# A change to a kernel

A Trainium2 kernel in Tile for eight cores. Each change is traced through the code before it is run; then its result is given, and at the end why.

## The inputs

From the reference program:

~~~python
D_MODEL = 1024
BATCH = 1
SEQ = 1024
DEPTH = 1
CHUNK = 64
Q_BLOCK = 128
N_HEADS_ATTN = 8
HEAD_DIM = 64
V_HEAD_DIM = 2 * HEAD_DIM
QK_WIDTH = N_HEADS_ATTN * 2 * HEAD_DIM
ATTN_WIDTH = N_HEADS_ATTN * V_HEAD_DIM
POOL_WINDOWS = (2, 4, 8, 16)
N_POOL_GROUPS = len(POOL_WINDOWS)
POOL_WIDTH = D_MODEL
POOL_GROUP_WIDTH = POOL_WIDTH // N_POOL_GROUPS
N_BRANCHES = 2
IN_WIDTH = 2 * QK_WIDTH + ATTN_WIDTH + POOL_WIDTH + N_BRANCHES * D_MODEL
D_FF = 4 * D_MODEL
NUM_BUCKETS = 32
MAX_DISTANCE = 128
NORM_EPS = 1e-6
SUBLN_EPS = 1e-5
NEG_INF = -1e30
kernel_name = "chunk_causal_diffattn_pool_gated_hybrid"
_drawn_inputs = setup_float32
def setup_float32(seed: int = 0) -> dict:
    key = jax.random.key(0)
    ks = jax.random.split(key, 20)
    f32 = jnp.float32
    nrm = lambda k, shape, s: jax.random.normal(k, shape, f32) * s
    return {
        "x": nrm(ks[0], (BATCH, SEQ, D_MODEL), 1.0),
        "ln_mix_g": 1.0 + nrm(ks[1], (DEPTH, D_MODEL), 0.02),
        "w_in": nrm(ks[2], (DEPTH, D_MODEL, IN_WIDTH), D_MODEL ** -0.5),
        "rel_bias_table": nrm(ks[3], (NUM_BUCKETS, N_HEADS_ATTN), 0.5),
        "lambda_q1": nrm(ks[4], (DEPTH, HEAD_DIM), 0.1),
        "lambda_k1": nrm(ks[5], (DEPTH, HEAD_DIM), 0.1),
        "lambda_q2": nrm(ks[6], (DEPTH, HEAD_DIM), 0.1),
        "lambda_k2": nrm(ks[7], (DEPTH, HEAD_DIM), 0.1),
        "subln_g": 1.0 + nrm(ks[8], (DEPTH, V_HEAD_DIM), 0.02),
        "w_proj_attn": nrm(ks[9], (DEPTH, ATTN_WIDTH, D_MODEL), ATTN_WIDTH ** -0.5),
        "w_pool_grp": nrm(ks[10], (DEPTH, N_POOL_GROUPS, POOL_GROUP_WIDTH, POOL_GROUP_WIDTH), POOL_GROUP_WIDTH ** -0.5),
        "pool_scale": 1.0 + nrm(ks[11], (DEPTH, POOL_WIDTH), 0.02),
        "w_proj_pool": nrm(ks[12], (DEPTH, POOL_WIDTH, D_MODEL), POOL_WIDTH ** -0.5),
        "w_out": nrm(ks[13], (DEPTH, D_MODEL, D_MODEL), D_MODEL ** -0.5),
        "ln_mlp_g": 1.0 + nrm(ks[14], (DEPTH, D_MODEL), 0.02),
        "w_mlp_up": nrm(ks[15], (DEPTH, D_MODEL, D_FF), D_MODEL ** -0.5),
        "w_mlp_down": nrm(ks[16], (DEPTH, D_FF, D_MODEL), D_FF ** -0.5),
        "ln_final_g": 1.0 + nrm(ks[17], (D_MODEL,), 0.02),
    }
def setup_float32(seed=0):
    import zlib
    import numpy as np
    out = dict(_drawn_inputs(seed))
    spreads = {}
    factors = {'ln_mix_g': 2.938,
     'lambda_k1': 4.504,
     'lambda_q2': 4.8,
     'subln_g': 53.491,
     'pool_scale': 17.472,
     'ln_mlp_g': 10.74,
     'ln_final_g': 8.198}
    for name, (base, spread) in spreads.items():
        noise = np.random.default_rng([zlib.crc32(name.encode()), seed]).standard_normal(out[name].shape)
        drawn = base * np.exp(spread * noise) if base else spread * noise
        out[name] = __import__('jax').numpy.asarray(drawn.astype(out[name].dtype))
    for name, factor in factors.items():
        out[name] = (out[name] * factor).astype(out[name].dtype)
    return out
def setup_inputs():
    return {k: jnp.asarray(v).astype(jnp.bfloat16) for k, v in setup_float32(0).items()}
~~~

## The kernel

This version passes the check below.

~~~python
import math
import numpy as np
import ml_dtypes
from concourse import mybir, bass
from concourse.libnrt import PhysicalAddress, get_dma_mask_from_physical, logical_to_physical_core_id
from concourse.kernels.custom_comms.operand import DstId, remote_transfer
BF = mybir.dt.bfloat16
F32 = mybir.dt.float32
ALU = mybir.AluOpType
ACTF = mybir.ActivationFunctionType
AX = mybir.AxisListType
GR = [list(range(8))]
P = 128
EPS = 1e-6
SUB_EPS = 1e-5
LAM_INIT = 0.8 - 0.6 * math.exp(-0.3 * 0)
def input_shard_spec():
    c = ("core_a", "core_b", "hbm")
    return {"rel_bias_table": (None, c)}
def _bucket(rel):
    nb, max_exact = 16, 8
    out = []
    for r in rel:
        n = abs(int(r))
        b = nb if r > 0 else 0
        if n < max_exact:
            out.append(b + n)
        else:
            v = np.log(np.float32(n) / np.float32(max_exact)) / np.float32(math.log(128 / max_exact)) * np.float32(nb - max_exact)
            out.append(b + min(max_exact + int(np.float32(v)), nb - 1))
    return out
def _onehot():
    rel = [n - 255 for n in range(384)]
    m = np.zeros((32, 384), np.float32)
    for n, b in enumerate(_bucket(rel)):
        m[b, n] += 1.0
        m[15, n] -= 1.0
    return m
def _band():
    t = np.zeros((8, 128, 4, 128), np.float32)
    tp, tt = np.meshgrid(np.arange(128), np.arange(128), indexing="ij")
    eye = np.eye(128, dtype=np.float32)
    for c in range(8):
        w = (2, 4, 8, 16)[c // 2]
        inside = (tt - tp >= 0) & (tt - tp < w)
        t[c, :, 0] = inside / w - eye
        t[c, :, 1] = (tt + 128 - tp < w) / w
        first = inside / np.minimum(tt + 1, w) - eye
        hi = first.astype(ml_dtypes.bfloat16).astype(np.float32)
        t[c, :, 2] = hi
        t[c, :, 3] = first - hi
    return t.reshape(8 * 128, 512).astype(ml_dtypes.bfloat16)
def _cores(arm):
    lg = arm.logical
    me = lg % 8
    node4 = arm.node_id_4 & 1
    phys = [logical_to_physical_core_id(lg - me + r, node4, trn_type="TRN2") for r in range(8)]
    return me, phys
def _a2a(tc, cc, sem, src, dst):
    for arm in tc.SwitchCoreId([mybir.EngineType.Pool], n=256):
        me, phys = _cores(arm)
        masks = [get_dma_mask_from_physical(phys[me], phys[r]) for r in range(8)]
        taken, tr = 0, []
        for r in sorted(range(8), key=lambda r: bin(masks[r]).count("1")):
            free = masks[r] & ~taken
            eng = [e for e in range(16) if free >> e & 1][:2]
            m = sum(1 << e for e in eng)
            taken |= m
            pa = PhysicalAddress.from_phys(phys[r])
            tr.append(remote_transfer(dst_ids=[DstId(rid=pa.rid, pnc=pa.pnc)], dma_engine_mask=m,
                                      remote_sem=cc.sems[sem].sem, src=src[:, r, :], dst=dst[:, me, :]))
        cc.remote_dma_fused(tr)
    cc.wait_inc(cc.sems[sem], 16, acquire=[dst[:]])
def _send0(tc, cc, sem, src, dst, waits=()):
    for arm in tc.SwitchCoreId([mybir.EngineType.Pool], n=256):
        me, phys = _cores(arm)
        m = get_dma_mask_from_physical(phys[me], phys[0])
        eng = [e for e in range(16) if m >> e & 1][:8]
        pa = PhysicalAddress.from_phys(phys[0])
        cc.remote_dma_fused([remote_transfer(dst_ids=[DstId(rid=pa.rid, pnc=pa.pnc)],
                                             dma_engine_mask=sum(1 << e for e in eng),
                                             remote_sem=cc.sems[sem].sem, src=src, dst=dst(me))])
        if me == 0:
            for k, t in waits:
                cc.wait_inc(cc.sems[k], 64, acquire=[t[:]])
def kernel(tc, ins, outs):
    nc = tc.nc
    out = outs[0]
    V, S, G, T, SP = nc.vector, nc.scalar, nc.gpsimd, nc.tensor, nc.sync
    ident_d = nc.inline_tensor(np.eye(128).astype(ml_dtypes.bfloat16), name="c_ident")
    flip_d = nc.inline_tensor(np.ascontiguousarray(np.eye(128)[::-1]).astype(ml_dtypes.bfloat16), name="c_flip")
    oh_d = nc.inline_tensor(_onehot().astype(ml_dtypes.bfloat16), name="c_onehot")
    band_d = nc.inline_tensor(_band(), name="c_band")
    x_d = ins["x"][0]
    win_d = ins["w_in"][0].rearrange("(k p) (s c) -> p k s c", p=P, s=6)
    with tc.sbuf_pool(name="keep", bufs=1) as kp, \
         tc.sbuf_pool(name="wts", bufs=13) as wp, \
         tc.sbuf_pool(name="work", bufs=2) as wk, \
         tc.psum_pool(name="ps", bufs=2) as pp, \
         nc.allow_non_contiguous_dma(reason="small strided loads"), \
         nc.allow_low_precision(reason="bf16 operands"), \
         tc.manual_schedule():
        early = tc.sbuf_pool(name="early", bufs=1, side="right")
        ep = early.__enter__()
        xt = [ep.tile([P, 1024], BF, name=f"x{i}") for i in range(8)]
        win = [ep.tile([P, 8, P], BF, name=f"win{s}") for s in range(4)]
        wg = ep.tile([P, 8, 256], BF, name="wg")
        ident = kp.tile([P, P], BF, name="ident")
        flip = kp.tile([P, P], BF, name="flip")
        g1 = kp.tile([P, 8], BF, name="g1")
        tab = kp.tile([32, 1], BF, name="tab")
        oh = ep.tile([32, 384], BF, name="oh")
        for i in range(4):
            SP.dma_start(out=xt[i][:], in_=x_d[i * P:(i + 1) * P, :])
        G.dma_start(out=ident[:], in_=ident_d[:, :])
        G.dma_start(out=tab[:], in_=ins["rel_bias_table"][:, :])
        G.dma_start(out=oh[:], in_=oh_d[:, :])
        G.dma_start(out=g1[:], in_=ins["ln_mix_g"][0].rearrange("(k p) -> p k", p=P))
        G.dma_start(out=flip[:], in_=flip_d[:, :])
        pid = SP.partition_id()
        for s in range(3):
            SP.dma_start(out=win[s][:], in_=win_d[:, :, s, bass.ds(pid * P, P)])
        for i in range(4, 8):
            SP.dma_start(out=xt[i][:], in_=x_d[i * P:(i + 1) * P, :])
        warm = kp.tile([P, 512], BF, name="warm")
        V.memset(warm[:], 0.0)
        one = kp.tile([P, 1], F32, name="one")
        V.memset(one[:], 1.0)
        S.activation(out=one[:], in_=one[:], func=ACTF.Exp)
        def heat(n, cols=512):
            wps = pp.tile([P, 512], F32, name="mm")
            for _ in range(n):
                T.matmul(out=wps[:, :cols], lhsT=warm[:, 0:P], rhs=warm[:, :cols], start=True, stop=True)
        heat(8)
        bsb = kp.tile([1, 384], BF, name="bsb")
        hank = kp.tile([P, 256], BF, name="hank")
        bv = bsb[0:1, :]
        hsrc = bass.AP(tensor=bv.tensor, offset=bv.offset, ap=[[bv.ap[0][0], 1], [1, P], [1, 256]])
        def ld_hank():
            bps = pp.tile([P, 384], F32, name="mm")
            T.matmul(out=bps[0:1, :], lhsT=tab[:], rhs=oh[:], start=True, stop=True)
            S.copy(out=bsb[:], in_=bps[0:1, :])
            SP.dma_start(out=hank[:], in_=hsrc)
        mhalf = kp.tile([P, 1], F32, name="mhalf")
        V.memset(mhalf[:], -0.5)
        qz = ep.tile([P, 2, 1024], BF, name="qz")
        V.memset(qz[64:128, 0, :], 0.0)
        V.memset(qz[0:64, 1, :], 0.0)
        hT = ep.tile([P, 8, 1024], BF, name="hT")
        kT = ep.tile([P, 1024], BF, name="kT")
        vt = ep.tile([P, 8, P], BF, name="vt")
        ut = ep.tile([P, 8, P], BF, name="ut")
        ssq = kp.tile([P, 8], F32, name="ssq")
        ms = kp.tile([P, 8], F32, name="ms")
        rs = kp.tile([P, 8], F32, name="rs")
        sqa = wk.tile([P, 1024], BF, name="p0")
        sqv = wk.tile([P, 1024], BF, name="p1")
        def stats(i, act):
            if act:
                S.activation(out=sqa[:], in_=xt[i][:], func=ACTF.Square, accum_out=ssq[:, i:i + 1])
            else:
                V.scalar_tensor_tensor(out=sqv[:], in0=xt[i][:], scalar=1.0, in1=xt[i][:], op0=ALU.mult, op1=ALU.mult, accum_out=ssq[:, i:i + 1])
        def rstd(i):
            V.tensor_scalar(out=ms[:, i:i + 1], in0=ssq[:, i:i + 1], scalar1=1.0 / 1024, scalar2=EPS, op0=ALU.mult, op1=ALU.add)
            G.tensor_tensor(out=rs[:, i:i + 1], in0=ms[:, i:i + 1], in1=mhalf[:], op=ALU.pow)
        def scale_x(i):
            V.tensor_scalar(out=xt[i][:], in0=xt[i][:], scalar1=rs[:, i:i + 1], scalar2=None, op0=ALU.mult)
        def trans(i, act):
            tp = pp.tile([P, 8, P], BF, name="tp")
            for k in range(8):
                T.transpose(out=tp[:, k, :], in_=xt[i][:, k * P:(k + 1) * P], identity=ident[:])
            if act:
                S.copy(out=hT[:, :, i * P:(i + 1) * P], in_=tp[:])
            else:
                V.tensor_copy(out=hT[:, :, i * P:(i + 1) * P], in_=tp[:])
        def fold(eng, w, c):
            eng.tensor_tensor(out=w[:], in0=w[:], in1=g1[:].unsqueeze(2).to_broadcast([P, 8, c]), op=ALU.mult)
        def pj(w, n):
            ps = pp.tile([P, 512], F32, name="mm")
            for k in range(8):
                T.matmul(out=ps[:], lhsT=w[:, k, :], rhs=hT[:, k, n * 512:(n + 1) * 512], start=(k == 0), stop=(k == 7))
            return ps
        def pj_q(n):
            sl = slice(n * 512, (n + 1) * 512)
            ps = pj(win[0], n)
            S.mul(out=qz[0:64, 0, sl], in_=ps[0:64, :], mul=0.125)
            S.mul(out=qz[64:128, 1, sl], in_=ps[64:128, :], mul=0.125)
        def pj_k(n):
            ps = pj(win[1], n)
            S.copy(out=kT[:, n * 512:(n + 1) * 512], in_=ps[:])
        def pj_tok(w, dst, n):
            ps = pp.tile([P, 4, P], F32, name="mm")
            for b in range(4):
                t0 = (n * 4 + b) * P
                for k in range(8):
                    T.matmul(out=ps[:, b, :], lhsT=hT[:, k, t0:t0 + P], rhs=w[:, k, :], start=(k == 0), stop=(k == 7))
            V.tensor_copy(out=dst[:, n * 4:(n + 1) * 4, :], in_=ps[:])
        stats(0, True)
        stats(1, False)
        rstd(0)
        rstd(1)
        scale_x(0)
        stats(2, True)
        scale_x(1)
        stats(3, True)
        rstd(2)
        trans(0, False)
        scale_x(2)
        ld_hank()
        lamv = ep.tile([P, 4, 64], BF, name="lamv")
        for j, n in enumerate(("lambda_q1", "lambda_k1", "lambda_q2", "lambda_k2")):
            SP.dma_start(out=lamv[:, j, :], in_=ins[n][0].partition_broadcast(P))
        gsub = kp.tile([P, 1], BF, name="gsub")
        SP.dma_start(out=gsub[:], in_=ins["subln_g"][0].rearrange("(p o) -> p o", o=1))
        SP.dma_start(out=win[3][:], in_=win_d[:, :, 3, bass.ds(pid * P, P)])
        SP.dma_start(out=wg[:], in_=ins["w_in"][0].rearrange("(k p) c -> p k c", p=P)[:, :, bass.ds(pid * 256 + 4096, 256)])
        band = ep.tile([P, 4, P], BF, name="band")
        SP.dma_start(out=band[:], in_=band_d[bass.ds(pid * P, P), :].rearrange("p (a t) -> p a t", a=4))
        psc = kp.tile([P, 8], BF, name="psc")
        SP.dma_start(out=psc[:], in_=ins["pool_scale"][0].rearrange("(k p) -> p k", p=P))
        gm = kp.tile([P, 8], BF, name="gm")
        SP.dma_start(out=gm[:], in_=ins["ln_mlp_g"][0].rearrange("(k p) -> p k", p=P))
        wgrp = kp.tile([P, 4, 2, 256], BF, name="wgrp")
        SP.dma_start(out=wgrp[:], in_=ins["w_pool_grp"][0].rearrange("g (h p) d -> p g h d", p=P))
        xo = kp.tile([P, 1024], BF, name="xo")
        SP.dma_start(out=xo[:], in_=x_d[bass.ds(pid * P, P), :])
        gf = kp.tile([P, 1024], BF, name="gf")
        SP.dma_start(out=gf[:], in_=ins["ln_final_g"][:].partition_broadcast(P))
        def ld_cols(ap, j):
            return ap.rearrange("(k p) c -> p k c", p=P)[:, :, j * 512:(j + 1) * 512], [8, 512]
        def ld_rows(ap, j):
            return ap.rearrange("(k p) c -> p k c", p=P)[:, j * 4:(j + 1) * 4, :], [4, 1024]
        views = ([ld_cols(ins["w_proj_pool"][0], j) for j in range(2)] + [ld_cols(ins["w_proj_attn"][0], j) for j in range(2)]
                 + [ld_cols(ins["w_out"][0], j) for j in range(2)] + [ld_cols(ins["w_mlp_up"][0], j) for j in range(8)]
                 + [ld_rows(ins["w_mlp_down"][0], j) for j in range(8)])
        big = []
        def load(upto):
            first = len(big)
            for view, shape in views[first:upto]:
                t = wp.tile([P] + shape, BF, name="big")
                if first and len(big) == first:
                    G.memset(t[:, 0, 0:2], 0.0)
                SP.dma_start(out=t[:], in_=view)
                big.append(t)
        load(5)
        rstd(3)
        trans(1, True)
        scale_x(3)
        trans(2, False)
        trans(3, True)
        fold(G, win[0], P)
        fold(V, win[1], P)
        fold(G, win[2], P)
        stats(4, True)
        stats(5, False)
        pj_q(0)
        stats(6, True)
        stats(7, False)
        rstd(4)
        rstd(5)
        scale_x(4)
        scale_x(5)
        rstd(6)
        rstd(7)
        scale_x(6)
        scale_x(7)
        pj_k(0)
        pj_tok(win[2], vt, 0)
        trans(4, False)
        trans(5, True)
        trans(6, False)
        trans(7, True)
        fold(G, win[3], P)
        fold(G, wg, 256)
        lt = ep.tile([P, 64], F32, name="lt")
        ls = kp.tile([P, 2], F32, name="ls")
        for j in range(2):
            V.scalar_tensor_tensor(out=lt[:], in0=lamv[:, 2 * j, :], scalar=1.0, in1=lamv[:, 2 * j + 1, :], op0=ALU.mult, op1=ALU.mult, accum_out=ls[:, j:j + 1])
        le = kp.tile([P, 2], F32, name="le")
        S.activation(out=le[:], in_=ls[:], func=ACTF.Exp)
        nlam = kp.tile([P, 1], F32, name="nlam")
        V.scalar_tensor_tensor(out=nlam[:], in0=le[:, 1:2], scalar=-LAM_INIT, in1=le[:, 0:1], op0=ALU.add, op1=ALU.subtract)
        gsubf = kp.tile([P, 1], F32, name="gsubf")
        V.tensor_scalar(out=gsubf[:], in0=gsub[:], scalar1=1.0 - LAM_INIT, scalar2=None, op0=ALU.mult)
        V.memset(hank[64:128, 192:256], -1e30)
        srcz = kp.tile([P, 8, P], BF, name="srcz")
        dstz = kp.tile([P, 8, P], BF, name="dstz")
        srcg = kp.tile([P, 8, 256], BF, name="srcg")
        dstg = kp.tile([P, 8, 256], BF, name="dstg")
        oT = kp.tile([P, 8, P], BF, name="oT")
        def half_T(w, n, evac):
            box = []
            def u0():
                box.append(pp.tile([P, 512], F32, name="mm"))
                for k in range(4):
                    T.matmul(out=box[0][:], lhsT=w[:, k, :], rhs=hT[:, k, n * 512:(n + 1) * 512], start=(k == 0), stop=False)
            def u1():
                for k in range(4, 8):
                    T.matmul(out=box[0][:], lhsT=w[:, k, :], rhs=hT[:, k, n * 512:(n + 1) * 512], start=False, stop=(k == 7))
                return lambda: evac(box[0], n)
            return [u0, u1]
        def half_tok(w, dst, n):
            box = []
            def part(b0):
                for b in (b0, b0 + 1):
                    t0 = (n * 4 + b) * P
                    for k in range(8):
                        T.matmul(out=box[0][:, b, :], lhsT=hT[:, k, t0:t0 + P], rhs=w[:, k, :], start=(k == 0), stop=(k == 7))
            def u0():
                box.append(pp.tile([P, 4, P], F32, name="mm"))
                part(0)
            def u1():
                part(2)
                return lambda: V.tensor_copy(out=dst[:, n * 4:(n + 1) * 4, :], in_=box[0][:])
            return [u0, u1]
        def ev_q(ps, n):
            sl = slice(n * 512, (n + 1) * 512)
            S.mul(out=qz[0:64, 0, sl], in_=ps[0:64, :], mul=0.125)
            S.mul(out=qz[64:128, 1, sl], in_=ps[64:128, :], mul=0.125)
        def ev_k(ps, n):
            S.copy(out=kT[:, n * 512:(n + 1) * 512], in_=ps[:])
        def ev_g(j):
            def ev(ps, n):
                S.activation(out=srcg[:, n * 4:(n + 1) * 4, j * P:(j + 1) * P], in_=ps[:].rearrange("p (b t) -> p b t", t=P), func=ACTF.Tanh, scale=0.5)
            return ev
        def pj_z(n):
            def u():
                ps = pp.tile([P, 4, P], F32, name="mm")
                for b in range(4):
                    t = n * 4 + b
                    mats = [(t, 2), (t, 3)] if t == 0 else [(t, 0), (t - 1, 1)]
                    for e, (tb, m) in enumerate(mats):
                        T.matmul(out=ps[:, b, :], lhsT=ut[:, tb, :], rhs=band[:, m, :], start=(e == 0), stop=(e == 1))
                return lambda: V.tensor_copy(out=srcz[:, n * 4:(n + 1) * 4, :], in_=ps[:])
            return [u]
        zz = kp.tile([P, 8, P], BF, name="zz")
        def grp(h):
            def u():
                ps = pp.tile([P, 4, P], F32, name="mm")
                for q in range(4):
                    g, d = 2 * h + q // 2, q % 2
                    for e in range(2):
                        T.matmul(out=ps[:, q, :], lhsT=wgrp[:, g, e, d * P:(d + 1) * P], rhs=dstz[:, 2 * g + e, :], start=(e == 0), stop=(e == 1))
                return lambda: V.tensor_tensor(out=zz[:, 4 * h:4 * h + 4, :], in0=ps[:], in1=psc[:, 4 * h:4 * h + 4].unsqueeze(2).to_broadcast([P, 4, P]), op=ALU.mult)
            return [u]
        def gated(dst, h, ps, r0):
            V.scalar_tensor_tensor(out=dst.rearrange("p (a j) t -> p a (j t)", j=2), in0=dstg[:, r0 + 2 * h:r0 + 2 + 2 * h, :], scalar=1.0,
                                   in1=ps[:].rearrange("p (a j) t -> p a (j t)", j=2), op0=ALU.add, op1=ALU.mult)
        def proj_half(w, rhs, ps):
            for b in range(4):
                for k in range(8):
                    T.matmul(out=ps[:, b, :], lhsT=w[:, k, b * P:(b + 1) * P], rhs=rhs[:, k, :], start=(k == 0), stop=(k == 7))
        oR = kp.tile([P, 8, P], BF, name="oR")
        coll = tc.collective(replica_groups=GR, shared_outs=[dstz[:], dstg[:], oR[:]], sems=3)
        cc = coll.__enter__()
        st = {}
        def qk(i, c):
            L = (i + 1) * P
            if c == 0:
                st[i] = dict(nm=wk.tile([P, 2], F32, name="nm"), l=wk.tile([P, 2], F32, name="lsum"), p=[None, None])
            s = st[i]
            sp = pp.tile([P, 1024], F32, name="S")
            b0 = max(0, (i - 1) * P)
            for n0 in range(0, L, 512):
                n1 = min(n0 + 512, L)
                lo, hi = max(n0, b0), n1
                has_b = hi > lo
                T.matmul(out=sp[:, n0:n1], lhsT=qz[:, c, i * P:(i + 1) * P], rhs=kT[:, n0:n1], start=True, stop=not has_b)
                if has_b:
                    h0 = lo - (i - 1) * P
                    T.matmul(out=sp[:, lo:hi], lhsT=flip[:], rhs=hank[:, h0:h0 + hi - lo], start=False, stop=True)
            V.tensor_reduce(out=s["nm"][:, c:c + 1], in_=sp[:, :L], op=ALU.max, axis=AX.X, negate=True)
            s["p"][c] = pt = wk.tile([P, 1024], BF, name=f"p{c}")
            def ex():
                S.activation(out=pt[:, :L], in_=sp[:, :L], func=ACTF.Exp, bias=s["nm"][:, c:c + 1], accum_out=s["l"][:, c:c + 1])
            return ex
        def combine(i):
            s, L = st[i], (i + 1) * P
            r1 = wk.tile([P, 1], F32, name="r1")
            V.reciprocal(out=r1[:], in_=s["l"][:, 1:2])
            sc = wk.tile([P, 1], F32, name="sc")
            V.scalar_tensor_tensor(out=sc[:], in0=r1[:], scalar=nlam[:], in1=s["l"][:, 0:1], op0=ALU.mult, op1=ALU.mult)
            s["a"] = at = wk.tile([P, 1024], BF, name="at")
            V.scalar_tensor_tensor(out=at[:, :L], in0=s["p"][1][:, :L], scalar=sc[:], in1=s["p"][0][:, :L], op0=ALU.mult, op1=ALU.add)
        def turn(i):
            s = st[i]
            tp = pp.tile([P, 8, P], BF, name="tp")
            for j in range(i + 1):
                T.transpose(out=tp[:, j, :], in_=s["a"][:, j * P:(j + 1) * P], identity=ident[:])
            s["aT"] = aT = wk.tile([P, 8, P], BF, name="aT")
            S.copy(out=aT[:, :i + 1, :], in_=tp[:, :i + 1, :])
        def pv(i):
            s = st[i]
            op = pp.tile([P, P], F32, name="tp")
            for j in range(i + 1):
                T.matmul(out=op[:], lhsT=s["aT"][:, j, :], rhs=vt[:, j, :], start=(j == 0), stop=(j == i))
            oss = wk.tile([P, 1], F32, name="oss")
            oj = wk.tile([P, P], BF, name="oj")
            S.activation(out=oj[:], in_=op[:], func=ACTF.Square, accum_out=oss[:])
            e2 = wk.tile([P, 1], F32, name="e2")
            V.tensor_scalar(out=e2[:], in0=s["l"][:, 0:1], scalar1=s["l"][:, 0:1], scalar2=SUB_EPS, op0=ALU.mult, op1=ALU.mult)
            om = wk.tile([P, 1], F32, name="om")
            V.scalar_tensor_tensor(out=om[:], in0=oss[:], scalar=1.0 / P, in1=e2[:], op0=ALU.mult, op1=ALU.add)
            orr = wk.tile([P, 1], F32, name="orr")
            G.tensor_tensor(out=orr[:], in0=om[:], in1=mhalf[:], op=ALU.pow)
            s["op"], s["orr"] = op, orr
        def onorm(i):
            s = st[i]
            s["on"] = on = wk.tile([P, P], BF, name="on")
            V.tensor_scalar(out=on[:], in0=s["op"][:], scalar1=s["orr"][:], scalar2=None, op0=ALU.mult)
        def oturn(i):
            s = st[i]
            tp2 = pp.tile([P, P], BF, name="tp")
            T.transpose(out=tp2[:], in_=s["on"][:], identity=ident[:])
            S.mul(out=oT[:, i, :], in_=tp2[:], mul=gsubf[:])
        units = (half_T(win[0], 1, ev_q) + half_T(win[1], 1, ev_k) + half_tok(win[2], vt, 1) + half_tok(win[3], ut, 0) + half_tok(win[3], ut, 1)
                 + pj_z(0) + pj_z(1) + half_T(wg[:, :, 0:P], 0, ev_g(0)) + half_T(wg[:, :, 0:P], 1, ev_g(0))
                 + half_T(wg[:, :, P:2 * P], 0, ev_g(1)) + half_T(wg[:, :, P:2 * P], 1, ev_g(1)))
        plan = {0: (2, 1), 1: (2, 1), 2: (2, 1), 3: (2, 1), 7: (2, 1), 6: (2, 1), 5: (2, 0), 4: (0, 0)}
        def fill(n):
            ev = []
            for _ in range(n):
                e = units.pop(0)()
                if e:
                    ev.append(e)
            return ev
        order = (0, 1, 2, 3, 7, 6, 5, 4)
        qk(0, 0)()
        qk(0, 1)()
        for pos, i in enumerate(order):
            n = order[pos + 1] if pos < 7 else None
            if n is not None:
                qk(n, 0)()
            ev = fill(plan[i][0])
            if pos > 0:
                onorm(order[pos - 1])
                oturn(order[pos - 1])
            combine(i)
            for e in ev:
                e()
            if i == 7:
                _a2a(tc, cc, 0, srcz, dstz)
                load(8)
            if i == 4:
                _a2a(tc, cc, 1, srcg, dstg)
                load(10)
            ex1 = qk(n, 1) if n is not None else None
            turn(i)
            if ex1:
                ex1()
            ev = fill(plan[i][1])
            if i == 4:
                ev = [f() for f in grp(0) + grp(1)]
            for e in ev:
                e()
            pv(i)
        early.__exit__(None, None, None)
        lpool = tc.sbuf_pool(name="late", bufs=1, side="right", reuse_waits="tile")
        lp = lpool.__enter__()
        m1 = lp.tile([P, 8, P], F32, name="m1")
        for h in range(2):
            ps = pp.tile([P, 4, P], F32, name="mm")
            proj_half(big[h], zz, ps)
            if h == 0:
                onorm(4)
                oturn(4)
                _a2a(tc, cc, 2, oT, oR)
                coll.__exit__(None, None, None)
                load(22)
            gated(m1[:, 4 * h:4 * h + 4, :], h, ps, 4)
        m2 = lp.tile([P, 8, P], F32, name="m2")
        mT = lp.tile([P, 8, P], BF, name="mT")
        for h in range(2):
            hs = slice(4 * h, 4 * h + 4)
            ps = pp.tile([P, 4, P], F32, name="mm")
            proj_half(big[2 + h], oR, ps)
            gated(m2[:, hs, :], h, ps, 0)
            V.tensor_tensor(out=mT[:, hs, :], in0=m2[:, hs, :], in1=m1[:, hs, :], op=ALU.add)
        x2 = lp.tile([P, 1024], F32, name="x2")
        x2b = lp.tile([P, 1024], BF, name="x2b")
        ss2 = kp.tile([P, 2], F32, name="ss2")
        h2T = lp.tile([P, 8, P], BF, name="h2T")
        sj = lp.tile([P, 1024], BF, name="sj")
        xp = [pp.tile([P, 512], F32, name="S") for _ in range(2)]
        for h in range(2):
            for k in range(4):
                T.matmul(out=xp[h][:], lhsT=mT[:, k, :], rhs=big[4 + h][:, k, :], start=(k == 0), stop=False)
        for h in range(2):
            for k in range(4, 8):
                T.matmul(out=xp[h][:], lhsT=mT[:, k, :], rhs=big[4 + h][:, k, :], start=False, stop=(k == 7))
        for h in range(2):
            hs = slice(h * 512, (h + 1) * 512)
            V.scalar_tensor_tensor(out=x2b[:, hs], in0=xp[h][:], scalar=0.5, in1=xo[:, hs], op0=ALU.mult, op1=ALU.add)
        for h in range(2):
            tp = pp.tile([P, 4, P], BF, name="tp")
            for k in range(4):
                T.transpose(out=tp[:, k, :], in_=x2b[:, (4 * h + k) * P:(4 * h + k + 1) * P], identity=ident[:])
            V.tensor_tensor(out=h2T[:, 4 * h:4 * h + 4, :], in0=tp[:], in1=gm[:, 4 * h:4 * h + 4].unsqueeze(2).to_broadcast([P, 4, P]), op=ALU.mult)
        for h in range(2):
            hs = slice(h * 512, (h + 1) * 512)
            V.scalar_tensor_tensor(out=x2[:, hs], in0=xp[h][:], scalar=0.5, in1=xo[:, hs], op0=ALU.mult, op1=ALU.add)
        actT = lp.tile([P, 32, P], BF, name="actT")
        def up(f, ps, k0, k1):
            for b in range(4):
                for k in range(k0, k1):
                    T.matmul(out=ps[:, b, :], lhsT=big[6 + f][:, k, b * P:(b + 1) * P], rhs=h2T[:, k, :], start=(k == 0 and b == 0), stop=(k == 7), skip_group_check=True)
        def act(f, ps):
            rl = wk.tile([P, 4, P], F32, name="p0")
            S.activation(out=rl[:], in_=ps[:], func=ACTF.Relu)
            V.tensor_tensor(out=actT[:, f * 4:f * 4 + 4, :], in0=rl[:], in1=rl[:], op=ALU.mult)
        ups = [pp.tile([P, 4, P], F32, name="mm") for _ in range(2)]
        for f in range(2):
            up(f, ups[f], 0, 4)
        for f in range(2):
            up(f, ups[f], 4, 8)
            act(f, ups[f])
        for h in range(2):
            hs = slice(h * 512, (h + 1) * 512)
            S.activation(out=sj[:, hs], in_=x2[:, hs], func=ACTF.Square, accum_out=ss2[:, h:h + 1])
        sm = kp.tile([P, 1], F32, name="sm")
        V.tensor_tensor(out=sm[:], in0=ss2[:, 0:1], in1=ss2[:, 1:2], op=ALU.add)
        sm2 = kp.tile([P, 1], F32, name="sm2")
        V.tensor_scalar(out=sm2[:], in0=sm[:], scalar1=1.0 / 1024, scalar2=EPS, op0=ALU.mult, op1=ALU.add)
        r2 = kp.tile([P, 1], F32, name="r2")
        V.reciprocal(out=r2[:], in_=sm2[:])
        for f in range(2, 8):
            ps = pp.tile([P, 4, P], F32, name="mm")
            up(f, ps, 0, 8)
            act(f, ps)
        fin = lp.tile([P, 2, 8, 512], BF, name="fin")
        G.memset(fin[:], 0.0)
        rr = lp.tile([P, 8, 1], F32, name="rr")
        G.memset(rr[:], 0.0)
        yd = [pp.tile([P, 512], F32, name="S") for _ in range(2)]
        def down(fb, h):
            T.matmul(out=yd[h][:], lhsT=actT[:, fb, :], rhs=big[14 + fb // 4][:, fb % 4, h * 512:(h + 1) * 512], start=(fb == 0), stop=(fb == 31))
        for fb in range(16):
            down(fb, 0)
            down(fb, 1)
        for h in range(2):
            for fb in range(16, 32):
                down(fb, h)
        x3 = lp.tile([P, 1024], F32, name="x3")
        x3g = lp.tile([P, 1024], BF, name="x3g")
        ss3 = kp.tile([P, 2], F32, name="ss3")
        sm3 = kp.tile([P, 1], F32, name="sm3")
        sm4 = kp.tile([P, 1], F32, name="sm4")
        r3 = kp.tile([P, 1], F32, name="r3")
        with tc.collective(replica_groups=GR, shared_outs=[fin[:], rr[:]], sems=3) as cc:
            for h in range(2):
                hs = slice(h * 512, (h + 1) * 512)
                V.scalar_tensor_tensor(out=x3[:, hs], in0=yd[h][:], scalar=r2[:], in1=x2[:, hs], op0=ALU.mult, op1=ALU.add)
                S.activation(out=sj[:, hs], in_=x3[:, hs], func=ACTF.Square, accum_out=ss3[:, h:h + 1])
                V.tensor_tensor(out=x3g[:, hs], in0=x3[:, hs], in1=gf[:, hs], op=ALU.mult)
                _send0(tc, cc, h, x3g[:, hs], lambda me, h=h: fin[:, h, me, :])
            V.tensor_tensor(out=sm3[:], in0=ss3[:, 0:1], in1=ss3[:, 1:2], op=ALU.add)
            V.tensor_scalar(out=sm4[:], in0=sm3[:], scalar1=1.0 / 1024, scalar2=EPS, op0=ALU.mult, op1=ALU.add)
            G.tensor_tensor(out=r3[:], in0=sm4[:], in1=mhalf[:], op=ALU.pow)
            _send0(tc, cc, 2, r3[:], lambda me: rr[:, me, :], [(0, fin), (1, fin), (2, rr)])
        for r in range(8):
            V.tensor_scalar(out=fin[:, :, r, :], in0=fin[:, :, r, :], scalar1=rr[:, r, :], scalar2=None, op0=ALU.mult)
            SP.dma_start(out=out[0][r * P:(r + 1) * P, :].rearrange("p (h f) -> p h f", h=2), in_=fin[:, :, r, :])
        lpool.__exit__(None, None, None)
~~~

## The check

Each version is built for the chip and then run in the instruction-level simulator with its race detector on. The run must end, and the outputs must be finite and agree with the reference within bounds. A version can fail by a data race, a semaphore race, a deadlock, NaN or inf, wrong values, a read of memory that it has not written, or a refusal by the build. The simulator fills memory that was never written with NaN and refuses most reads of bytes that still belong to an earlier tile. Tile gives a tile its slot at its first write; tiles of one tag take their slots in the order in which the code first writes them, while other ready work may be reordered; a deadlock over slots is found when the kernel is built.

## Change 1, to the kernel above

~~~diff
--- before.py
+++ after.py
@@ -131,7 +131,7 @@
             wps = pp.tile([P, 512], F32, name="mm")
             for _ in range(n):
                 T.matmul(out=wps[:, :cols], lhsT=warm[:, 0:P], rhs=warm[:, :cols], start=True, stop=True)
-        heat(8)
+        heat(12)
         bsb = kp.tile([1, 384], BF, name="bsb")
         hank = kp.tile([P, 256], BF, name="hank")
         bv = bsb[0:1, :]
@@ -204,8 +204,11 @@
         scale_x(1)
         stats(3, True)
         rstd(2)
+        rstd(3)
         trans(0, False)
+        heat(2)
         scale_x(2)
+        scale_x(3)
         ld_hank()
         lamv = ep.tile([P, 4, 64], BF, name="lamv")
         for j, n in enumerate(("lambda_q1", "lambda_k1", "lambda_q2", "lambda_k2")):
@@ -243,35 +246,32 @@
                 SP.dma_start(out=t[:], in_=view)
                 big.append(t)
         load(5)
-        rstd(3)
         trans(1, True)
-        scale_x(3)
+        heat(2)
         trans(2, False)
+        heat(1)
         trans(3, True)
+        heat(1)
         fold(G, win[0], P)
         fold(V, win[1], P)
         fold(G, win[2], P)
         stats(4, True)
         stats(5, False)
+        stats(6, True)
         pj_q(0)
-        stats(6, True)
-        stats(7, False)
         rstd(4)
         rstd(5)
         scale_x(4)
         scale_x(5)
+        stats(7, False)
         rstd(6)
         rstd(7)
         scale_x(6)
         scale_x(7)
         pj_k(0)
-        pj_tok(win[2], vt, 0)
         trans(4, False)
         trans(5, True)
-        trans(6, False)
-        trans(7, True)
-        fold(G, win[3], P)
-        fold(G, wg, 256)
+        pj_tok(win[2], vt, 0)
         lt = ep.tile([P, 64], F32, name="lt")
         ls = kp.tile([P, 2], F32, name="ls")
         for j in range(2):
@@ -283,6 +283,10 @@
         gsubf = kp.tile([P, 1], F32, name="gsubf")
         V.tensor_scalar(out=gsubf[:], in0=gsub[:], scalar1=1.0 - LAM_INIT, scalar2=None, op0=ALU.mult)
         V.memset(hank[64:128, 192:256], -1e30)
+        trans(6, False)
+        trans(7, True)
+        fold(G, win[3], P)
+        fold(G, wg, 256)
         srcz = kp.tile([P, 8, P], BF, name="srcz")
         dstz = kp.tile([P, 8, P], BF, name="dstz")
         srcg = kp.tile([P, 8, 256], BF, name="srcg")
@@ -346,8 +350,16 @@
         def gated(dst, h, ps, r0):
             V.scalar_tensor_tensor(out=dst.rearrange("p (a j) t -> p a (j t)", j=2), in0=dstg[:, r0 + 2 * h:r0 + 2 + 2 * h, :], scalar=1.0,
                                    in1=ps[:].rearrange("p (a j) t -> p a (j t)", j=2), op0=ALU.add, op1=ALU.mult)
-        def proj_half(w, rhs, ps):
-            for b in range(4):
+        pm0 = []
+        def half_P(h):
+            def u0():
+                pm0.append(pp.tile([P, 4, P], F32, name="mm"))
+                proj_half(big[h], zz, pm0[0], 0, 2)
+            def u1():
+                proj_half(big[h], zz, pm0[0], 2, 4)
+            return [u0, u1]
+        def proj_half(w, rhs, ps, b0=0, b1=4):
+            for b in range(b0, b1):
                 for k in range(8):
                     T.matmul(out=ps[:, b, :], lhsT=w[:, k, b * P:(b + 1) * P], rhs=rhs[:, k, :], start=(k == 0), stop=(k == 7))
         oR = kp.tile([P, 8, P], BF, name="oR")
@@ -394,16 +406,19 @@
             op = pp.tile([P, P], F32, name="tp")
             for j in range(i + 1):
                 T.matmul(out=op[:], lhsT=s["aT"][:, j, :], rhs=vt[:, j, :], start=(j == 0), stop=(j == i))
-            oss = wk.tile([P, 1], F32, name="oss")
+            s["oss"] = oss = wk.tile([P, 1], F32, name="oss")
             oj = wk.tile([P, P], BF, name="oj")
             S.activation(out=oj[:], in_=op[:], func=ACTF.Square, accum_out=oss[:])
+            s["op"] = op
+        def onrm(i):
+            s, oss = st[i], st[i]["oss"]
             e2 = wk.tile([P, 1], F32, name="e2")
             V.tensor_scalar(out=e2[:], in0=s["l"][:, 0:1], scalar1=s["l"][:, 0:1], scalar2=SUB_EPS, op0=ALU.mult, op1=ALU.mult)
             om = wk.tile([P, 1], F32, name="om")
             V.scalar_tensor_tensor(out=om[:], in0=oss[:], scalar=1.0 / P, in1=e2[:], op0=ALU.mult, op1=ALU.add)
             orr = wk.tile([P, 1], F32, name="orr")
             G.tensor_tensor(out=orr[:], in0=om[:], in1=mhalf[:], op=ALU.pow)
-            s["op"], s["orr"] = op, orr
+            s["orr"] = orr
         def onorm(i):
             s = st[i]
             s["on"] = on = wk.tile([P, P], BF, name="on")
@@ -416,58 +431,68 @@
         units = (half_T(win[0], 1, ev_q) + half_T(win[1], 1, ev_k) + half_tok(win[2], vt, 1) + half_tok(win[3], ut, 0) + half_tok(win[3], ut, 1)
                  + pj_z(0) + pj_z(1) + half_T(wg[:, :, 0:P], 0, ev_g(0)) + half_T(wg[:, :, 0:P], 1, ev_g(0))
                  + half_T(wg[:, :, P:2 * P], 0, ev_g(1)) + half_T(wg[:, :, P:2 * P], 1, ev_g(1)))
-        plan = {0: (2, 1), 1: (2, 1), 2: (2, 1), 3: (2, 1), 7: (2, 1), 6: (2, 1), 5: (2, 0), 4: (0, 0)}
+        units += grp(0) + grp(1) + half_P(0)
+        plan = {0: (2, 1), 1: (2, 1), 2: (2, 1), 3: (2, 1), 7: (2, 1), 6: (2, 1), 5: (2, 1), 4: (2, 1)}
         def fill(n):
             ev = []
             for _ in range(n):
-                e = units.pop(0)()
-                if e:
-                    ev.append(e)
+                if units:
+                    e = units.pop(0)()
+                    if e:
+                        ev.append(e)
             return ev
         order = (0, 1, 2, 3, 7, 6, 5, 4)
         qk(0, 0)()
         qk(0, 1)()
         for pos, i in enumerate(order):
             n = order[pos + 1] if pos < 7 else None
+            prev = order[pos - 1] if pos > 0 else None
+            prev2 = order[pos - 2] if pos > 1 else None
             if n is not None:
                 qk(n, 0)()
             ev = fill(plan[i][0])
-            if pos > 0:
-                onorm(order[pos - 1])
-                oturn(order[pos - 1])
+            if prev2 is not None:
+                onorm(prev2)
             combine(i)
             for e in ev:
                 e()
+            ex1 = qk(n, 1) if n is not None else None
+            turn(i)
+            if prev is not None:
+                pv(prev)
+            if ex1:
+                ex1()
+            if prev2 is not None:
+                oturn(prev2)
             if i == 7:
                 _a2a(tc, cc, 0, srcz, dstz)
                 load(8)
-            if i == 4:
+            for e in fill(plan[i][1]):
+                e()
+            if prev is not None:
+                onrm(prev)
+            if i == 5:
                 _a2a(tc, cc, 1, srcg, dstg)
                 load(10)
-            ex1 = qk(n, 1) if n is not None else None
-            turn(i)
-            if ex1:
-                ex1()
-            ev = fill(plan[i][1])
-            if i == 4:
-                ev = [f() for f in grp(0) + grp(1)]
-            for e in ev:
-                e()
-            pv(i)
+        pv(4)
+        onorm(5)
+        onrm(4)
+        oturn(5)
         early.__exit__(None, None, None)
         lpool = tc.sbuf_pool(name="late", bufs=1, side="right", reuse_waits="tile")
         lp = lpool.__enter__()
         m1 = lp.tile([P, 8, P], F32, name="m1")
-        for h in range(2):
-            ps = pp.tile([P, 4, P], F32, name="mm")
-            proj_half(big[h], zz, ps)
-            if h == 0:
-                onorm(4)
-                oturn(4)
-                _a2a(tc, cc, 2, oT, oR)
-                coll.__exit__(None, None, None)
-                load(22)
-            gated(m1[:, 4 * h:4 * h + 4, :], h, ps, 4)
+        assert not units
+        pm1 = pp.tile([P, 4, P], F32, name="mm")
+        proj_half(big[1], zz, pm1, 0, 2)
+        onorm(4)
+        oturn(4)
+        _a2a(tc, cc, 2, oT, oR)
+        coll.__exit__(None, None, None)
+        load(22)
+        proj_half(big[1], zz, pm1, 2, 4)
+        gated(m1[:, 0:4, :], 0, pm0[0], 4)
+        gated(m1[:, 4:8, :], 1, pm1, 4)
         m2 = lp.tile([P, 8, P], F32, name="m2")
         mT = lp.tile([P, 8, P], BF, name="mT")
         for h in range(2):
~~~

### Trace

1. Hunks in order.
- `heat(8)` becomes `heat(12)`; extra `heat` calls write tag "mm".
- `rstd(3)`, `scale_x(3)`, `stats(6)`, `stats(7)`, `pj_tok(win[2], vt, 0)`, `trans(6/7)` and two folds move.
- `half_P` and `pm0` are new: `proj_half(big[0], zz, ...)` becomes two units on one "mm" tile.
- `pv` is split: the e2/om/orr part becomes `onrm`.
- `units` gains `grp(0)+grp(1)+half_P(0)`; `plan` gives three units to every block.
- The loop runs `pv` one trip late and `onorm`/`oturn` two trips late. Both exchanges move. This touches tags "tp", "mm", "lsum", "S" and the tile `zz`.
- The tail uses `pm0[0]` and `pm1`.

2. `heat`. Its matmuls have `start=True, stop=True`, read `warm` (memset before) and have no reader. The tile is released by T itself, and the next "mm" tile follows on the same queue. Closed.

3. Early moves. `rstd(3)` needs `ssq[:,3]`, written by `stats(3, True)`, which still stands above it. `scale_x(3)` precedes `trans(3, True)`. `stats(6)` and `stats(7)` read raw `xt` and stay before `scale_x(6)` and `scale_x(7)`. `pj_tok(win[2], vt, 0)` reads `hT` columns 0..511, filled by `trans(0..3)`. `trans(6)` and `trans(7)` still come before any unit that reads columns 512 and up. Closed.

4. Unit count. half_T q 2, k 2, vt 2, ut 2+2, z 2, gates 8, grp 2, half_P 2 = 24; plan 8 x 3 = 24. `assert not units` holds. By trip:
- pos0 (i=0): q u0,u1 | k u0
- pos1 (i=1): k u1, vt u0 | vt u1
- pos2 (i=2): ut0 u0,u1 | ut1 u0
- pos3 (i=3): ut1 u1, z0 | z1
- pos4 (i=7): g u0,u1 | g u0
- pos5 (i=6): g u1, g u0 | g u1
- pos6 (i=5): g u0,u1 | grp0
- pos7 (i=4): grp1, half_P u0 | half_P u1

5. Exchanges. `srcz` is complete after z1's copy at pos3, and the first exchange is at pos4. `srcg` is complete after the pos6 evacuations, and the second exchange comes at the end of pos6. grp0 at pos6 reads `dstz` after the `wait_inc` inside `_a2a`. Closed.

6. Does half_P u0 at pos7 find `zz` written? `fill(2)` calls grp1's `u()`, which returns a lambda for the write of `zz[:, 4:8, :]`; the lambda goes into `ev`. The same `fill` then calls u0, whose matmuls read `rhs[:, k, :]` for k = 0..7. The lambdas run only after `combine(4)` (`for e in ev: e()`). So in code order `zz[:, 4:8, :]` is read before any write. `zz` lies in "keep" with one buffer that nothing held before, so those bytes are NaN in the simulator. The matmuls into `pm0` blocks 0 and 1 are thus a read of memory that it has not written. This is a certain fault if the version gets as far as running.

7. Slots of tag "lsum" (two in `wk`). l(i) is first written by `ex` of `qk(i,0)`, one trip before its own. Its last reader was e2 in `pv(i)`, in trip i; it is now e2 in `onrm(prev)`, at the end of the following trip. At `qk(n, 0)()` three are wanted: l(prev), l(i), l(n). So the S exp of `qk(n,0)` must wait for V's e2(prev), written later in the same trip. Does that wait close a cycle?

8. pos1 (n=2, i=1, prev=0). S stands at ex(2,0). V goes on: reduce(2,0), combine(1), reduce(2,1), vt copy, e2(0). The vt copy needs T: turn(1), pv(0), vt u1. There is no oturn, and turn(1) and pv(0) take the two "tp" slots. e2(0) runs, l(0) is freed, S moves.

9. pos2 (n=3, i=2, prev=1, prev2=0). S stands at ex(3,0). T does turn(2) and pv(1), then stops at oturn(0), since both "tp" slots are held. The second fill is ut1 u0, which returns no evacuation, so V reaches e2(1) without T. S moves.

10. pos3 (n=7, i=3, prev=2, prev2=1), in queue order:
- S: ex(7,0) needs a third "lsum" slot; l(2) and l(3) hold both, and l(2) is read last by e2(2). Behind ex(7,0): the `S.copy` of turn(3), Square(2), the S.mul of oturn(1).
- T: turn(3) takes one "tp" slot, freed by the S.mul of oturn(0); pv(2) takes the one that onorm(1) freed. oturn(1) then needs a slot: turn(3)'s waits for its `S.copy`, and op(2) is held until onorm(2) at pos4. T stops. The z1 matmuls stand behind it.
- V: onorm(1), combine(3), the ut1 and z0 copies and reduce(7,1) pass. Next is z1's `V.tensor_copy` into `srcz`, which needs the z1 matmuls. e2(2) from `onrm(prev)` comes after that copy.
The ring is ex(7,0) -> e2(2) -> z1 copy -> z1 matmuls -> oturn(1) -> S.copy of turn(3) -> ex(7,0). It closes.

11. Could the builder escape it? With engine queues in code order, no. If the builder put e2(2) ahead of the z1 copy on V, the ring would open, since e2(2) needs only l(2). The block runs under `tc.manual_schedule()`, and the interleaving is written by hand, which speaks for code order per engine; its body is not printed. The Trainium skill's PSUM page calls the ScalarE and VectorE queues strict FIFO, so nothing passes a blocked instruction once issued. Slot waits on later releases alone are not fatal: `load(22)` has SP wait on tiles read afterwards.

12. Remaining places. `pv(4)` after the loop: op(5) holds one "tp" slot, and the other is freed by oturn(6)'s S.mul; closed. `pm0` and `pm1` fill both "mm" slots, and the next "mm" tile comes after both `gated` calls. `m1` is written after `coll.__exit__`, and `gated` reads `dstg` acquired at pos6. Closed.

13. Weighing. Two faults stand. The "lsum" ring at pos3 is met at build time if queues keep code order; the early read of `zz` follows on any schedule and would show as a read of memory that it has not written. The forecast is a deadlock over slots, with a read of unwritten memory as the alternative should the builder hoist e2.

Verdict before the run: it deadlocks (chance of passing: 3 in 100).

### Result

The version deadlocked.

~~~text
concourse.bass_interp.DeadlockException: Deadlock detected!
Tile lsum_643 (needed by I-650, InstActivation from kernel.py::387) is waiting for a slot of tag 'lsum' (without tag= or offset=, a tile's tag is its name) of pool 'work' (bufs=2); all of that tag's slots are held by lsum_474, lsum_549.
Tile tp_707 (needed by I-708, InstMatmult from kernel.py::429) is waiting for a slot of tag 'tp' (without tag= or offset=, a tile's tag is its name) of pool 'ps' (bufs=2); all of that tag's slots are held by tp_692, tp_699.
If the tiles on a line above must be live at the same time, raise bufs= for their tag or give some of them another tag.
Core 0, ins I-698, InstTensorCopy from kernel.py::403 deadlocked waiting for instruction I-650, InstActivation from kernel.py::387 to start in instruction I-698
Core 0, ins I-705, InstActivation from kernel.py::411 deadlocked waiting for instruction I-698, InstTensorCopy from kernel.py::403 to start in instruction I-705
Core 0, ins I-706, InstActivation from kernel.py::387 deadlocked waiting for instruction I-705, InstActivation from kernel.py::411 to start in instruction I-706
Core 0, ins I-709, InstActivation from kernel.py::430 deadlocked waiting for instruction I-708, InstMatmult from kernel.py::429 to complete in instruction I-709
Core 0, ins I-709, InstActivation from kernel.py::430 deadlocked waiting for instruction I-706, InstActivation from kernel.py::387 to start in instruction I-709
Core 0, ins I-711, InstMatmult from kernel.py::337 deadlocked waiting for instruction I-708, InstMatmult from kernel.py::429 to start in instruction I-711
Core 0, ins I-712, InstMatmult from kernel.py::337 deadlocked waiting for instruction I-711, InstMatmult from kernel.py::337 to start in instruction I-712
Core 0, ins I-713, InstMatmult from kernel.py::337 deadlocked waiting for instruction I-712, InstMatmult from kernel.py::337 to start in instruction I-713
[cut]
~~~

## Trying a fix

Steps 6, 7 and 10 already found both faults. lsum_643, wanted by I-650 (line 387, `ex`), is l(7); lsum_474 and lsum_549 are l(2) and l(3). tp_707 for I-708 (429) is the blocked oturn(1) of the ring. The message is cut before V. Step 6's early `zz` read needs its own cure.

~~~diff
--- before.py
+++ after.py
@@ -395,4 +395,6 @@
             s["a"] = at = wk.tile([P, 1024], BF, name="at")
             V.scalar_tensor_tensor(out=at[:, :L], in0=s["p"][1][:, :L], scalar=sc[:], in1=s["p"][0][:, :L], op0=ALU.mult, op1=ALU.add)
+            s["e2"] = e2 = wk.tile([P, 1], F32, name="e2")
+            V.tensor_scalar(out=e2[:], in0=s["l"][:, 0:1], scalar1=s["l"][:, 0:1], scalar2=SUB_EPS, op0=ALU.mult, op1=ALU.mult)
         def turn(i):
             s = st[i]
@@ -412,7 +414,5 @@
             s["op"] = op
         def onrm(i):
-            s, oss = st[i], st[i]["oss"]
-            e2 = wk.tile([P, 1], F32, name="e2")
-            V.tensor_scalar(out=e2[:], in0=s["l"][:, 0:1], scalar1=s["l"][:, 0:1], scalar2=SUB_EPS, op0=ALU.mult, op1=ALU.mult)
+            s, oss, e2 = st[i], st[i]["oss"], st[i]["e2"]
             om = wk.tile([P, 1], F32, name="om")
             V.scalar_tensor_tensor(out=om[:], in0=oss[:], scalar=1.0 / P, in1=e2[:], op0=ALU.mult, op1=ALU.add)
@@ -433,5 +433,5 @@
                  + half_T(wg[:, :, P:2 * P], 0, ev_g(1)) + half_T(wg[:, :, P:2 * P], 1, ev_g(1)))
         units += grp(0) + grp(1) + half_P(0)
-        plan = {0: (2, 1), 1: (2, 1), 2: (2, 1), 3: (2, 1), 7: (2, 1), 6: (2, 1), 5: (2, 1), 4: (2, 1)}
+        plan = {0: (2, 1), 1: (2, 1), 2: (2, 1), 3: (2, 1), 7: (2, 1), 6: (2, 1), 5: (2, 1), 4: (1, 2)}
         def fill(n):
             ev = []
~~~

With e2 computed in `combine(i)`, l(i) has its last read there, so only l(i) and l(n) are live at `qk(n, 0)()`. Tag "e2" then holds two tiles, e2(prev) and e2(i), which its two slots cover, and no SBUF is added. `plan[4] = (1, 2)` keeps 24 units and writes `zz[:, 4:8, :]` before half_P u0. Tags "tp" and "mm" recount without a ring. The remaining risk is a later fault among the moved exchanges that the deadlock hid. Chance of passing: 87 in 100.

The patched version passed the check.

The run confirms that the deadlock is gone and that the patched version passes; it was not run on a chip. The patch cures the fault: `lsum` needs two slots again. It gives up part of the deferral, since `e2` is computed in trip i again, now ahead of `pv(i)`, and at i = 4 it puts `half_P` u0 behind the transposes of `turn(4)`, the matmuls of `pv(5)` and the transpose of `oturn(6)`. No run tested the `e2` hunks and the `plan` hunk apart. The feared later fault among the exchanges did not show.

## Why change 1 failed

The rule that decides comes from the message: a tile waits while all slots of its tag are held, and here, under `tc.manual_schedule()`, an instruction waits for the earlier ones on its engine to start. A slot wait is harmless when the releasing read can run without the waiter; here, in the written order, it cannot.

In the kernel before change 1, `pv(i)` read l(i) in its own trip, so two tiles were live.

For `zz` the rule is code order: a read written ahead of its write finds unwritten bytes. In the kernel before change 1, `grp(0) + grp(1)` had their evacuations called before `proj_half(big[h], zz, ps)`.

On a chip. The build stops while the instructions are being ordered, so no program exists and nothing reaches a chip.

The trace in hindsight. The forecast was right. Step 10 decided it. Its list of S leaves out ex(7,1), I-706, which the message puts between Square and the `S.mul` of `oturn`; the ring is unchanged.

Step 11 left open whether the builder could put e2 ahead of the z1 copy, resting on the unprinted body of `manual_schedule`. The deadlock settles that no such escape was taken.

Step 6's early read of `zz` stands by the code but was not run. The patched version lacks it: with `4: (1, 2)` the evacuation of `grp(1)` is called before `half_P` u0.

To carry over. When a software-pipelining change delays a tile's last read by a trip, recount the live tiles of its tag against `bufs`; if one more is wanted, follow each engine's written order from the waiting first write to the releasing read and see whether that read needs the waiter.
